# A change to a kernel

A Trainium2 kernel in raw Bass. Each change is traced through the code before it is run; then its result is given, and at the end why.

## The inputs

From the reference program:

~~~python
D_MODEL = 1024
BATCH = 1
SEQ = 1024
DEPTH = 1
MIX_WIDTH = D_MODEL
HG_HEADS = 4
HG_DK = 128
HG_DV = 128
HG_KEY_WIDTH = HG_HEADS * HG_DK
HG_VAL_WIDTH = HG_HEADS * HG_DV
HG_CHUNK = 64
ATT_HEADS = 8
ATT_KV_HEADS = 2
ATT_GROUP = ATT_HEADS // ATT_KV_HEADS
ATT_HD = 64
ATT_Q_WIDTH = ATT_HEADS * ATT_HD
ATT_KV_WIDTH = ATT_KV_HEADS * ATT_HD
WINDOW = 128
ATT_BLOCK = 128
HG_COLS = 2 * HG_KEY_WIDTH + 2 * HG_VAL_WIDTH
ATT_COLS = ATT_Q_WIDTH + 2 * ATT_KV_WIDTH
IN_COLS = HG_COLS + ATT_COLS
D_FF = 2816
CONV_W = 3
EPS = 1e-6
POOL_WINDOWS = (2, 4, 8, 16)
N_POOL_GROUPS = len(POOL_WINDOWS)
POOL_GROUP_DIM = D_MODEL // 8
POOL_W = N_POOL_GROUPS * POOL_GROUP_DIM
FOX_HEADS = 8
FOX_HEAD_DIM = 64
FOX_W = FOX_HEADS * FOX_HEAD_DIM
Q_BLOCK = 128
OFF_POOL = 0
OFF_Q = OFF_POOL + POOL_W
OFF_K = OFF_Q + FOX_W
OFF_V = OFF_K + FOX_W
OFF_F = OFF_V + FOX_W
OFF_GP = OFF_F + FOX_HEADS
OFF_GF = OFF_GP + D_MODEL
IN_W = OFF_GF + D_MODEL
N_MEM = 256
X_HEADS = 4
def setup_inputs(seed=0):
    out = dict(first_inputs(seed))
    for name, value in second_inputs(seed + 1).items():
        if name != "x":
            out[name + "_2"] = value
    return out
def setup_inputs(seed=0):
    import zlib
    import numpy as np
    out = dict(_drawn_inputs(seed))
    spreads = {}
    factors = {'b_attn': 3.208,
     'hg_norm_w': 4.715,
     'sinks': 8.0,
     'norm_ffn_w': 3.562,
     'conv_b': 4.933,
     'conv_b_2': 8.0}
    for name, (base, spread) in spreads.items():
        noise = np.random.default_rng([zlib.crc32(name.encode()), seed]).standard_normal(out[name].shape)
        drawn = base * np.exp(spread * noise) if base else spread * noise
        out[name] = __import__('jax').numpy.asarray(drawn.astype(out[name].dtype))
    for name, factor in factors.items():
        out[name] = (out[name] * factor).astype(out[name].dtype)
    return out
~~~

## The kernel

This version passes the check below. Parts that the changes do not touch are left out, as marked.

~~~python
from contextlib import ExitStack
import concourse.bass as bass
from concourse import mybir
F32 = mybir.dt.float32
F32R = mybir.dt.float32r
BF16 = mybir.dt.bfloat16
I32 = mybir.dt.int32
U8 = mybir.dt.uint8
ALU = mybir.AluOpType
ACT = mybir.ActivationFunctionType
AX = mybir.AxisListType
P = 128
T = 1024
D = 1024
KT = D // P
HALF = 512
CH = 256
DFF = 2816
FG = DFF // CH
NBLK = T // P
MEM = 256
EPS = 1e-6
NEG = -1e30
HG = 4
LEVELS = 7
HG_SCALE = 128 ** -0.5
PARAM_ROWS = [
# ... lines 28 to 34 left out
PCOL = {}
# ... lines 36 to 40 left out
N_CONSTS = 28
N_MASK_STEPS = 3
N_PARAM_DMAS = sum(len(r) for r in PARAM_ROWS)
def weight_segments(a):
    def tiles(w):
        return w.rearrange("o (k p) n -> p (o k) n", p=P)
# ... lines 47 to 84 left out
        for slot, _ in chunks:
            used[slot] += iters
    return out
def program(nc, a, out):
# ... lines 89 to 102 left out
    with ExitStack() as ctx:
# ... lines 104 to 114 left out
        UH, UHf = two_names("UH", [P, KT, T])
        UL, ULf = two_names("UL", [P, KT, T])
        raw = [sb(f"raw{s}", [P, 2048]) for s in range(2)]
        WH, WHf = two_names("WH", [P, 7680])
# ... lines 119 to 124 left out
        aL, aLf = two_names("aL", [P, 2, T])
        prm = sb("prm", [P, 4, P])
        both_ident = sb("both_ident", [P, 2 * P])
        ident, turned_ident = both_ident[:, 0:P], both_ident[:, P:2 * P]
        ones = sb("ones", [P, P])
# ... lines 130 to 132 left out
        small = sb("small", [P, 104])
        natural = sb("natural", [P, 32])
        eps, eps_squared = small[:, 0:1], small[:, 1:2]
        nsink = small[:, 8:16]
        lb = small[:, 16:20]
        omlb = small[:, 20:24]
        psink = small[:, 76:84]
        binv = small[:, 72:73]
        invt = small[:, 84:100]
        sm = small[:, 24:64]
        XTf = XT[:].rearrange("p k t -> p (k t)")
        PS = ctx.enter_context(nc.psum_tensor("PS", [P, 8, HALF], F32))
        def pair(n):
            return PS[:, 2 * n:2 * n + 2, :].rearrange("p b n -> p (b n)")
        def sc(at, n):
            return SC[:, at:at + n]
        def half(h):
            return slice(h * HALF, (h + 1) * HALF)
        def pc(name, j=0):
            t, at, _ = PCOL[name]
            return prm[:, t, at + j:at + j + 1]
        xres = dram("xres", (D, T))
        zq1 = dram("zq1", (HG * P, T))
        zf1 = dram("zf1", (HG * P, T))
# ... lines 157 to 166 left out
        mk = dram("mk", (512, MEM))
        mv = dram("mv", (MEM, 512))
# ... lines 169 to 173 left out
        consts_ready, masks_ready = sem("consts_ready"), sem("masks_ready")
# ... lines 175 to 191 left out
        class Stage:
# ... lines 193 to 197 left out
            def count(self, what, total):
                return counter(f"{type(self).__name__.lower()}_{what}", total)
# ... lines 200 to 205 left out
            def after(self, e, back=1):
                if self.index > back and not self.follows:
                    e.wait_ge(pe_stage, self.index - back)
                    e.wait_ge(act_stage, self.index - back)
                    e.wait_ge(dve_stage, self.index - back)
# ... lines 211 to 221 left out
            return (wh[slot][:].rearrange("p (k n) -> p k n", n=n), wl[slot][:].rearrange("p (k n) -> p k n", n=n))
        XN = XTf.rearrange("p (b n) -> p b n", b=NBLK)
# ... lines 224 to 239 stand in the diff
                self.e, self.b = c("half_sums0", 1), c("half_sums1", 7)
            def load(self, sp, q):
                sp.dma_start(XN[:, 2 * q:2 * q + 2, :], a["x"].rearrange("o (b p) n -> p (o b) n", p=P)[:, 2 * q:2 * q + 2, :])\
# ... lines 243 to 245 left out
            def turned(self, h, k):
                if h == 0:
                    return sc(k * HALF, HALF)
                return (aHf, aLf)[k // 4][:, k % 4 // 2, half(k % 2)]
            def keep(self, act, h):
                act.wait_ge(*self.raw_done(KT * (h + 1)))
                xs = xres.rearrange("(k p) t -> p k t", p=P)[:, :, half(h)]
                if h == 0:
                    act.dma_start(xs, sc(0, 4 * T).rearrange("p (k n) -> p k n", k=KT)).then_inc(self.stored[0].sem, 16)
# ... lines 255 to 264 stand in the diff
                for t, names in enumerate(PARAM_ROWS):
                    for name, n in names:
                        _, at, _ = PCOL[name]
                        if name == "conv_w_2a":
                            src = a["conv_w_2"].rearrange("o c (m p) -> (o c m) p", p=P)[0:88]
                        elif name == "conv_w_2b":
                            src = a["conv_w_2"].rearrange("o c (m p) -> (o c m) p", p=P)[88:132]
                        elif name == "conv_w":
                            src = a[name].rearrange("o c (m p) -> (o c m) p", p=P)
                        elif len(a[name].shape) == 1:
# ... lines 275 to 287 stand in the diff
                    act.activation(natural[:, 10 + j:10 + j + n], natural[:, j:j + n], ACT.Ln, bias=eps, scale=1.0 / D).then_inc(self.ln.sem, 1)
# ... lines 289 to 399 stand in the diff
                bound(dve.tensor_tensor(sm[:, 20:24], sm[:, 12:16], sm[:, 16:20], ALU.add), 4)
# ... lines 401 to 406 stand in the diff
                self.on_tensor, self.totals = on_tensor, [counter(name, (KT - 1) * (len(on_tensor) > 0)) for name in ("pooling_full", "pooling_hi")]
                self.phases, self.banks, self.y, self.residual, self.store = phases, banks, y, residual, store
                kinds = [kind for kind, _ in phases]
                n, split = len(phases), kinds[-1] in ("split", "turned")
# ... lines 411 to 413 left out
                self.sq, self.acc, self.sums = s("sq", KT * own), [counter(f"half_acc{h}", (KT - 1) * (own - ((h, 1) in on_tensor))) for h in range(2)], s("sums", n)
# ... lines 415 to 425 left out
            def between(self, pe, h, pos, k):
                if (h, pos, k) == (0, 0, KT - 1):
                    pe.wait_ge(*self.added(2 * KT))
                if (h, pos, k) == (0, 1, 0):
                    self.add_up_both(pe, 1)
            def buf(self, slot, h):
                return sc(slot * T + h * HALF, HALF)
            def beside(self, pe, h, slot, k):
                if (h, slot, k) == (0, 0, 5 if self.on_tensor else 2):
                    self.add_up(pe, 1, 0)
                if self.on_tensor and (h, slot) == (0, 1) and 1 <= k < 5:
                    self.total(pe, 1, (2 * k - 2, 2 * k - 1))
# ... lines 438 to 484 left out
            def squares(self, act, h, p, ks):
                for k in ks:
                    act.wait_ge(*self.xn[h](k + 1))
                    self.square(act, h, p, k, XT[:, k, half(h)])
# ... lines 489 to 513 left out
            def rstd(self, act, h, p):
                self.logarithm(act, h, p)
                self.root(act, h, p)
# ... lines 517 to 543 left out
            def keep(self, act, h):
                act.wait_ge(*self.xn[h](KT))
                act.dma_start(xres.rearrange("(k p) t -> p k t", p=P)[:, :, half(h)], XT[:, :, half(h)]).then_inc(self.stored[h].sem, 16)
# ... lines 547 to 551 left out
            def high(self, act, h, ks):
                for k in ks:
                    act.wait_ge(*self.u_ready[h](self.u0 + k + 1))
                    act.activation(UH[:, k, half(h)], self.weighted_input(h, k), ACT.Copy).then_inc(self.hi[h].sem, 1)
# ... lines 556 to 564 left out
            def low(self, dve, h, k):
                dve.wait_ge(*self.hi[h](k + 1))
                dve.tensor_tensor(UL[:, k, half(h)], self.weighted_input(h, k), UH[:, k, half(h)].bitcast(F32),
                                  ALU.subtract).then_inc(self.lo[h].sem, 1)
# ... lines 569 to 644 left out
        class FFN(Stage):
# ... lines 646 to 666 left out
            def count(self, what, total):
                return counter(self.SHARED.get(what, "ffn_" + what), total)
# ... lines 669 to 1259 left out
            def gpsimd(self, pool):
                def units(c):
                    order = self.unit_order(c)
                    def high(j):
# ... lines 1264 to 1269 left out
                    def low(j):
# ... lines 1271 to 1284 left out
                def rows(n):
# ... lines 1286 to 1293 left out
                    for j in range(5):
                        if j < 4:
                            cols = slice(j * HALF, (j + 1) * HALF)
                            pool.tensor_copy(wh[slot][:, cols], raw[n % 2][:, cols]).then_inc(self.rows_hi.sem, 1)
                        if j:
                            cols = slice((j - 1) * HALF, j * HALF)
                            pool.wait_ge(*self.rows_hi(4 * n + j))
                            ins = pool.tensor_tensor(wl[slot][:, cols], raw[n % 2][:, cols], wh[slot][:, cols].bitcast(F32), ALU.subtract)
                    ins.then_inc(self.rows_ready.sem, 1)
# ... lines 1303 to 1306 left out
            def held(self):
                return {self.SLOTS[n % 3]: self.chunk_done(n) for n in range(self.CHUNKS - 3, self.CHUNKS)}
        class First(Stage):
            follows = True
# ... lines 1311 to 1316 stand in the diff
            def __init__(self, name, enter):
                self.enter = enter
                super().__init__(name)
            @staticmethod
            def parts(what):
                return 1 if what in ("mk", "mv") else 4
            @staticmethod
            def beside(h):
                return range(8) if h < HG - 1 else (0, 1, 2, 3, 5)
            def setup(self):
# ... lines 1327 to 1335 stand in the diff
                for what, _, seg, pos in self.CHUNKS:
                    at += self.parts(what)
                    release(seg, pos, self.q_full, at, 0)
                self.m_full, self.m_hi, self.m_lo = c("half_acc1", KT), c("half_hi0", KT), c("half_lo0", KT)
# ... lines 1340 to 1370 left out
                self.es = c("join_res1", 16)
                self.wQ = [self.b, self.k, self.q, self.v]
# ... lines 1373 to 1379 stand in the diff
                return self.M[l % 2][:, 0:HALF]
            def upper(self, l):
                return self.M[l % 2][:, HALF:T]
            def first_tiles(self, pe):
                for h in range(2):
                    for pos in range(2):
                        if h == 0:
                            pe.wait_ge(w_ready[pos], use("in1_fq", pos, 0) + 2)
                        H, L = weights(pos, KT)
# ... lines 1389 to 1397 stand in the diff
                    slot = segments[seg][1][pos][0]
# ... lines 1399 to 1405 stand in the diff
                            tokens = (2 * part, 2 * part + 1)
                        elif what == "mv":
# ... lines 1408 to 1428 left out
                        mm.then_inc(self.q_full.sem, 1)
# ... lines 1430 to 1439 stand in the diff
                        tr = pe.transpose(self.memory_tile(k)[:, b * P:(b + 1) * P], MN[:, b, k * P:(k + 1) * P], ident[:])
                    tr.then_inc(self.m_full.sem, 1)
            def memory_tile(self, k):
                return PS[:, 2 + k % 6, 0:MEM]
            def sums(self, pe, h):
                pe.wait_ge(*self.sq(h + 1))
# ... lines 1446 to 1452 left out
                def c(t, n):
                    return t[:, n * P:(n + 1) * P]
# ... lines 1455 to 1501 left out
            SPREAD = 3
# ... lines 1503 to 1506 left out
            def turn_values(self, pe):
                pe.wait_ge(*self.vz_done)
# ... lines 1509 to 1511 left out
                mm.then_inc(self.wV_turned.sem, 1)
            def window(self, pe, products):
                def scores(u):
# ... lines 1515 to 1519 left out
                        pe.wait_ge(*self.pr(HG * 8))
# ... lines 1521 to 1527 stand in the diff
                        r, t = i // 2, i % 2
                        rows = slice(r * 64, (r + 1) * 64)
                        mm = pe.matmul(self.scores_at(u)[:, i * CH:i * CH + nk * P], self.wQ[2 * g + t][rows, b * P:(b + 1) * P],
                                       self.wK[g][rows, k0 * P:(k0 + nk) * P], start=True, stop=True)
                    mm.then_inc(self.s_full.sem, 1)
                def turn(u):
# ... lines 1534 to 1536 left out
                    for j in range(nk):
                        for i in range(4):
                            tr = pe.transpose(PS[:, 2 + j, i * P:(i + 1) * P], self.wP[u % 3][:, i * CH + j * P:i * CH + (j + 1) * P], ident[:])
                    tr.then_inc(self.pt_full.sem, 1)
# ... lines 1541 to 1580 left out
            def scalar(self, act):
                uses, stored = [0] * 4, {}
                battn = PCOL["b_attn"][1]
                def store(j, dst, z, name):
# ... lines 1585 to 1630 stand in the diff
                                    store(j, {"f": zf1, "g": zg1, "q": zq1, "a": aq1}[what][rows, :], z, what + str(f))
                                elif what == "v":
                                    store(j, vt[:, 2 * part - 2:2 * part + 2, i * CH:(i + 1) * CH], z.rearrange("p (t n) -> p t n", t=4), f"v{i}{part // 2}")
                                elif what == "mk":
                                    store(j, mk[i * CH:(i + 1) * CH, :].rearrange("(f p) n -> p f n", p=P), o.rearrange("p (f n) -> p f n", f=2), "mk")
                                elif what == "mv":
# ... lines 1637 to 1643 stand in the diff
                        act.wait_ge(*stored[name])
                    act.dma_start(dst, src).then_inc(loaded.sem, 16)
                def load_rows(dst, src, h, loaded, what):
# ... lines 1647 to 1655 left out
                for n in range(self.AHEAD):
                    if n == 1:
                        for k in range(KT):
                            act.wait_ge(*self.m_full(k + 1))
                            if k == 0:
                                act.wait_ge(*self.enter.stored[1](32))
# ... lines 1662 to 1674 left out
                def squares(h):
                    act.wait_ge(*self.oo(h + 1))
                    if h:
                        act.wait_ge(*self.o_stored(16 * h))
                    act.activation(self.o, pair(3), ACT.Square).then_inc(self.sq.sem, 1)
# ... lines 1680 to 1766 left out
                def turned(u):
# ... lines 1768 to 1774 left out
                def high(u):
                    g, b = u // 8, u % 8
                    act.wait_ge(*self.wo_full(u + 1))
                    act.activation(UH[:, 4 + 2 * g:6 + 2 * g, b * P:(b + 1) * P], PS[:, 6 + u % 2, 0:CH].rearrange("p (t n) -> p t n", t=2),
                                   ACT.Copy).then_inc(self.wo_hi.sem, 1)
                for t in range(16 + 4):
# ... lines 1781 to 1786 left out
                    if t in self.HEADS_AT:
                        h = self.HEADS_AT.index(t)
                        act.wait_ge(*self.o_loaded(16))
                        act.activation(UH[:, h, :], ULf[:, h, :], ACT.Copy).then_inc(self.o_hi.sem, 1)
                    if t == 1:
                        root(last)
                    if t == 4:
                        act.wait_ge(*self.n2(HG))
                        act.activation(UH[:, last, :], self.o, ACT.Copy).then_inc(self.hi.sem, 1)
# ... lines 1796 to 1803 left out
                        act.dma_start(ULf[:, 0:last, :], o1.rearrange("(k p) t -> p k t", p=P)).then_inc(self.o_loaded.sem, 16)
# ... lines 1805 to 1810 stand in the diff
                                             op0=ALU.mult, op1=ALU.subtract).then_inc(self.m_lo.sem, 1)
# ... lines 1812 to 1826 left out
                def head_step(h, p):
# ... lines 1828 to 1836 left out
                    def decayed(l):
                        m = 64 >> l
                        _, e1 = halves(self.E[l % 2], m)
                        _, q1 = halves(self.q, m)
                        k, e0 = (t.rearrange("p (i a g h m) -> p i a g h m", a=2, h=2, m=m, i=NBLK // 2) for t in (self.k, self.E[l % 2]))
                        low = self.lower(l).rearrange("p (i g h m) -> p i g h m", h=2, m=m, i=NBLK // 2)
# ... lines 1843 to 1904 left out
                    if p == 7:
                        dve.wait_ge(*self.kv(h + 1))
                        for n in range(NBLK - 1):
                            s0, s1 = slice(n * P, (n + 1) * P), slice((n + 1) * P, (n + 2) * P)
                            if n == 0:
                                dve.tensor_copy(self.S[:, s1], pair(3)[:, s0]).then_inc(self.st.sem, 1)
                            else:
                                dve.wait_ge(*self.st(h * 7 + n))
                                dve.scalar_tensor_tensor(out=self.S[:, s1], in0=self.S[:, s0], scalar=self.ends[:, n:n + 1],
                                                         in1=pair(3)[:, s0], op0=ALU.mult, op1=ALU.add).then_inc(self.st.sem, 1)
# ... lines 1915 to 1920 stand in the diff
                    nk = self.window_keys(u % 8)[1]
# ... lines 1922 to 1951 left out
                def low(u):
                    g, b = u // 8, u % 8
                    dve.wait_ge(*self.wo_hi(u + 1))
                    t = UL[:, 4 + 2 * g:6 + 2 * g, b * P:(b + 1) * P]
                    dve.tensor_tensor(t, PS[:, 6 + u % 2, 0:CH].rearrange("p (t n) -> p t n", t=2),
                                      UH[:, 4 + 2 * g:6 + 2 * g, b * P:(b + 1) * P].bitcast(F32), ALU.subtract).then_inc(self.wo_lo.sem, 1)
                last = HG - 1
                for t in range(16 + 4):
                    if t < 16:
# ... lines 1961 to 1966 stand in the diff
                        gated(last)
                    if t == 5:
                        dve.wait_ge(*self.hi(1))
                        dve.tensor_tensor(UL[:, last, :], self.o, UH[:, last, :].bitcast(F32), ALU.subtract).then_inc(self.lo.sem, 1)
                    if 0 <= t - 4 < 16:
                        low(t - 4)
                    if t - 1 in self.HEADS_AT:
                        h = self.HEADS_AT.index(t - 1)
                        dve.wait_ge(*self.o_hi(h + 1))
                        dve.tensor_tensor(UL[:, h, :], ULf[:, h, :], UH[:, h, :].bitcast(F32), ALU.subtract).then_inc(self.o_lo.sem, 1)
        class Second(Stage):
# ... lines 1978 to 1980 left out
            AHEAD = 3
# ... lines 1982 to 2298 left out
            def high(self, act, gs):
                for g in gs:
                    act.activation(UH[:, g, :], XTf[:, g * T:(g + 1) * T], ACT.Copy).then_inc(self.hi.sem, 1)
# ... lines 2302 to 2321 left out
                def done(ins):
                    n[0] += 1
                    ins.then_inc(self.pool_steps.sem, 1)
                    dve.wait_ge(*self.pool_steps(n[0]))
# ... lines 2326 to 2434 left out
                def high(k):
                    if k % 2 == 0:
                        act.wait_ge(*second.turned_loaded[1 + k // 2](16))
                    act.activation(UH[:, 4 + k, :], (aHf, aLf)[k // 2][:, k % 2, :], ACT.Copy).then_inc(second.hi.sem, 1)
# ... lines 2439 to 2452 left out
                def low(k):
                    dve.wait_ge(*second.hi(4 + k + 1))
                    dve.tensor_tensor(UL[:, 4 + k, :], (aHf, aLf)[k // 2][:, k % 2, :], UH[:, 4 + k, :].bitcast(F32), ALU.subtract).then_inc(second.lo.sem, 1)
# ... lines 2456 to 2694 left out
                def turned(g):
                    act.wait_ge(*self.pt_full(2 * g + 2))
                    if g >= 1:
                        act.wait_ge(*self.o_full(g))
                    act.activation(self.PT[g // 4][0], PS[:, 4, :], ACT.Copy).then_inc(self.pt0.sem, 1)
                def high(g):
                    act.wait_ge(*self.o_full(g + 1))
                    act.activation(UH[:, g % 4, half(g // 4)], PS[:, 7, :], ACT.Copy).then_inc(self.o_hi.sem, 1)
# ... lines 2703 to 2791 left out
                def turned(g):
                    dve.wait_ge(*self.pt_full(2 * g + 2))
                    if g >= 1:
                        dve.wait_ge(*self.o_full(g))
                    dve.tensor_copy(self.PT[g // 4][1], PS[:, 5, :]).then_inc(self.pt1.sem, 1)
                def low(g):
                    dve.wait_ge(*self.o_hi(g + 1))
                    dve.tensor_tensor(UL[:, g % 4, half(g // 4)], PS[:, 7, :], UH[:, g % 4, half(g // 4)].bitcast(F32),
                                      ALU.subtract).then_inc(self.o_lo.sem, 1)
# ... lines 2801 to 2902 left out
            def rstd(self, act, b):
                act.wait_ge(*self.sq(2 * b + 2))
                act.wait_ge(*self.ln(b + 4 if b < 4 else 2 * b + 1))
                act.activation(natural[:, 24 + b:25 + b], natural[:, 2 * b + 1:2 * b + 2], ACT.Ln, bias=natural[:, 16 + b:17 + b], scale=1.0 / D).then_inc(self.ln.sem, 1)
                act.wait_ge(*self.ln(b + 5 if b < 4 else 2 * b + 2))
                act.activation(natural[:, 16 + b:17 + b], natural[:, 24 + b:25 + b], ACT.Exp, scale=-0.5).then_inc(self.rstd_ready.sem, 1)
# ... lines 2909 to 2931 left out
        enter = Enter("enter")
        first = First("first", enter)
# ... lines 2934 to 3084 left out
~~~

## The check

Each version is built for the chip and then run in the instruction-level simulator with its race detector on. The run must end, and the outputs must be finite and agree with the reference within bounds. A version can fail by a data race, a semaphore race, a deadlock, NaN or inf, wrong values, a read of memory that it has not written, or a refusal by the build. The simulator fills memory that was never written with NaN and refuses most reads of bytes that still belong to an earlier tile. The race detector takes semaphore waits and drains, with what follows from them, as order. Queue order serves between TensorE's matmuls and transposes, except in the row-tile case below; on another engine it does not order a compute instruction's write after an earlier compute instruction's read, whatever the distance. It also counts as data races, when nothing orders them, two engines on one PSUM bank and 32-partition quadrant, reads included; two matmuls from different row tiles of one tiling mode into one bank and quadrant; and two Pool instructions in which different Q7 cores both read or both write the same 16 partitions, the cores being counted from each operand's start partition. A wait on an engine's compute instruction covers its earlier compute instructions. Most reads of SBUF or PSUM bytes last written under another tensor's name are refused, padding included.

## Change 1, to the kernel above

~~~diff
--- before.py
+++ after.py
@@ -224,16 +224,20 @@
         MN = sc(4 * T, 2 * T).rearrange("p (b n) -> p b n", b=2)
         PR = ULf[:, 7, half(1)]
         MJ = XN[:, 0, :]
+        RS = WHf[:, 3 * 2048:3 * 2048 + T]
         UM = tuple(t[:].rearrange("p a (b n) -> p (a b) n", n=MEM) for t in (aH, aL))
         mem_loaded = counter("attend_loaded1", 16)
         class Enter(Stage):
             def setup(self):
                 c = counter
-                self.prm_loaded, self.p_full, self.v = self.count("prm_loaded", 16 * (N_PARAM_DMAS + 2)), self.count("p_full", 1), self.count("v", 0)
+                self.prm_loaded, self.p_full, self.p_done = self.count("prm_loaded", 16 * (N_PARAM_DMAS + 1)), self.count("p_full", 1), c("half_ln1", 1)
+                self.mix_loaded, self.mix_full, self.mix_done = c("hgrn_v_loaded", 16), c("join_full", 1), c("half_u0", 1)
+                self.diagonal, self.rows_full, self.rows_done = c("half_sq1", NBLK), c("half_acc1", 1), c("half_rstd1", 2)
+                self.mix = sm[:, 32:40]
                 self.x_loaded = [c(f"project_z_stored{q}", 16) for q in range(4)]
-                self.sq, self.ln, self.rs = c("half_sq0", 10), c("half_ln0", 3), c("half_rstd0", 3)
-                self.raw_full, self.raw_done = c("join_full", 2 * KT), c("join_free", 2 * KT)
-                self.by_act, self.by_dve = c("half_u0", 4), c("half_u1", 6)
+                self.sq, self.ln, self.rs = c("half_sq0", 10), c("half_ln0", 2), c("half_rstd0", 2)
+                self.raw_done = c("join_free", 2 * KT)
+                self.by_dve = c("half_u1", 2)
                 self.x_full = c("half_acc0", 2 * KT)
                 self.hi, self.lo = [c(f"half_hi{h}", KT) for h in range(2)], [c(f"half_lo{h}", KT) for h in range(2)]
                 self.stored = [c(f"half_stored{h}", 16 + 16 * h) for h in range(2)]
@@ -255,10 +259,8 @@
                     return
                 for j, t in enumerate((aHf, aLf)):
                     act.dma_start(xs[:, 4 * j:4 * j + 4, :], t[:].rearrange("p a (b n) -> p (a b) n", b=2)).then_inc(self.stored[1].sem, 16)
-            def raw_bank(self, h, k):
-                return k % 4 if h == 0 else 1 + 2 * (k % 2)
             def bank(self, h, k):
-                return 4 + k % 4 if h == 0 else (5, 7, 1, 3, 5, 7, 5, 7)[k]
+                return ((1, 3, 5, 7, 1, 3, 5, 7), (5, 7, 1, 3, 5, 7, 5, 7))[h][k]
             def scalar(self, act):
                 prow = PR.rearrange("p (t n) -> p t n", t=4)
                 act.wait_ge(consts_ready, 1)
@@ -275,13 +277,13 @@
                             src = a[name].rearrange("(m p) -> m p", p=P)
                         else:
                             src = a[name].rearrange("o (m p) -> (o m) p", p=P)[0:n]
-                        act.dma_start(prow[at:at + n, t, :], src).then_inc(self.prm_loaded.sem, 16)
+                        act.dma_start(prow[at:at + n, t, :], src).then_inc((self.mix_loaded if name == "norm_mix_w" else self.prm_loaded).sem, 16)
                 act.dma_start(small[0:1, 64:72], a["sinks"]).then_inc(self.prm_loaded.sem, 16)
                 act.dma_start(small[0:8, 72:73], a["b_forget_2"].rearrange("o n -> n o")).then_inc(self.prm_loaded.sem, 16)
                 def square(x, j):
-                    if j >= 3:
-                        act.wait_ge(*self.sq(j - 2))
-                    unused = UHf[:, 2 * (j % 3):2 * (j % 3) + 2, half(1)]
+                    if j >= 2:
+                        act.wait_ge(*self.sq(j - 1))
+                    unused = UHf[:, 4 + 2 * (j % 2):6 + 2 * (j % 2), half(1)]
                     act.activation(unused, x.rearrange("p (a n) -> p a n", a=2), ACT.Square, accum_out=natural[:, j:j + 1]).then_inc(self.sq.sem, 1)
                 def rstd(g, j, n):
                     act.wait_ge(*self.sq(j + n))
@@ -289,111 +291,113 @@
                     act.wait_ge(*self.ln(g + 1))
                     act.activation(natural[:, 20 + j:20 + j + n], natural[:, 10 + j:10 + j + n], ACT.Exp, scale=-0.5).then_inc(self.rs.sem, 1)
                     act.wait_ge(*self.rs(g + 1))
-                act.wait_ge(consts_ready, N_CONSTS)
-                for h in range(2):
-                    for b in range(4 * h, 4 * h + 4):
+                def squares(bs):
+                    for b in bs:
                         if b % 2 == 0:
                             act.wait_ge(*self.x_loaded[b // 2](16))
                         square(XN[:, b, :], b)
-                    rstd(h, 4 * h, 4)
-                    act.wait_ge(*self.raw_full(KT * (h + 1)))
-                    for b in (4 * h + 2, 4 * h + 3):
-                        act.activation(XN[:, b, :], XN[:, b, :], ACT.Copy, scale=natural[:, 20 + b:21 + b]).then_inc(self.by_act.sem, 1)
-                    self.keep(act, h)
-                    for k in range(KT):
+                def high(h, ks):
+                    for k in ks:
                         act.wait_ge(*self.x_full(KT * h + k + 1))
-                        act.activation(UH[:, k, half(h)], PS[:, self.bank(h, k), :], ACT.Copy, scale=pc("norm_mix_w", k))\
+                        act.activation(UH[:, k, half(h)], PS[:, self.bank(h, k), :], ACT.Copy, scale=self.mix[:, k:k + 1])\
                            .then_inc(self.hi[h].sem, 1)
+                act.wait_ge(consts_ready, N_CONSTS)
+                act.wait_ge(*self.mix_done(1))
+                high(0, range(KT))
+                squares((0, 1))
+                self.keep(act, 0)
+                squares((2, 3))
+                high(1, (0, 1))
+                squares((4, 5))
+                high(1, (2, 3))
+                squares((6, 7))
+                rstd(0, 0, NBLK)
+                high(1, range(4, KT))
+                self.keep(act, 1)
                 act.wait_ge(*mem_loaded(16))
                 for b in range(2):
                     act.activation(MJ, MN[:, b, :], ACT.Square, accum_out=natural[:, 8 + b:9 + b]).then_inc(self.sq.sem, 1)
                     act.wait_ge(*self.sq(9 + b))
-                rstd(2, 8, 2)
+                rstd(1, 8, 2)
                 act.wait_ge(*self.b(3))
                 act.activation(sm[:, 12:20], sm[:, 4:12], ACT.Exp).then_inc(self.e.sem, 1)
-            def raw_tiles(self, pe, h, ks):
+            def tiles(self, pe, h, ks):
                 for k in ks:
                     if k == 0:
                         for q in (2 * h, 2 * h + 1):
                             pe.wait_ge(*self.x_loaded[q](16))
                     if h == 0 and k >= 4:
-                        pe.wait_ge(*self.raw_done(k - 3))
+                        pe.wait_ge(*self.lo[0](k - 3))
                     if h == 1:
-                        pe.wait_ge(*self.raw_done(KT + max(0, k - 1)))
-                    for b in range(4):
-                        tr = pe.transpose(PS[:, self.raw_bank(h, k), b * P:(b + 1) * P], XN[:, 4 * h + b, k * P:(k + 1) * P], ident[:])
-                    tr.then_inc(self.raw_full.sem, 1)
-            def scaled_tiles(self, pe, h, ks):
-                for k in ks:
-                    if k == 0:
-                        pe.wait_ge(*self.by_act(2 * h + 2))
-                        pe.wait_ge(*self.by_dve(2 * h + 2))
-                    if k >= 4:
-                        pe.wait_ge(*self.lo[h](k - 1 if (h, k // 2) == (1, 3) else k - 3))
+                        pe.wait_ge(*(self.lo[0](min(7 + k, KT)) if k < 4 else self.lo[1](k - 3 if k < 6 else k - 1)))
                     for b in range(4):
                         tr = pe.transpose(PS[:, self.bank(h, k), b * P:(b + 1) * P], XN[:, 4 * h + b, k * P:(k + 1) * P], ident[:])
                     tr.then_inc(self.x_full.sem, 1)
             def tensor(self, pe):
                 pe.wait_ge(consts_ready, N_CONSTS)
-                self.raw_tiles(pe, 0, range(KT))
-                pe.wait_ge(*self.prm_loaded(16 * (N_PARAM_DMAS + 2)))
+                pe.wait_ge(*self.mix_loaded(16))
+                pe.transpose(PS[:, 6, 0:KT], PR[0:KT, 0:P], ident[0:KT, 0:KT]).then_inc(self.mix_full.sem, 1)
+                self.tiles(pe, 0, range(KT))
+            def params(self, pe):
+                pe.wait_ge(*self.prm_loaded(16 * (N_PARAM_DMAS + 1)))
+                pe.wait_ge(*self.mix_done(1))
                 for t in range(4):
                     pe.transpose(PS[:, 6, t * P:(t + 1) * P], PR[:, t * P:(t + 1) * P], ident[:])
-                pe.matmul(PS[:, 7, 0:8], ones[0:1, :], small[0:1, 64:72], start=True, stop=True).then_inc(self.p_full.sem, 1)
-                self.raw_tiles(pe, 1, (0, 1))
-                self.scaled_tiles(pe, 0, range(KT))
-            def between(self, pe, pos, k):
-                if pos == 0 and k in (1, 3, 5):
-                    self.raw_tiles(pe, 1, (k + 1, k + 2))
-                if (pos, k) == (1, 1):
-                    self.scaled_tiles(pe, 1, range(4))
-                if (pos, k) == (1, 5):
-                    self.scaled_tiles(pe, 1, (4, 5))
-                if (pos, k) == (1, 7):
-                    self.scaled_tiles(pe, 1, (6, 7))
+                pe.matmul(PS[:, 4, 0:8], ones[0:1, :], small[0:1, 64:72], start=True, stop=True).then_inc(self.p_full.sem, 1)
+            def rows(self, pe):
+                pe.wait_ge(*self.diagonal(NBLK))
+                pe.wait_ge(*self.lo[1](KT))
+                for x in range(2):
+                    mm = pe.matmul(PS[:, 5 + 2 * x, :], ones[:], RS[:, half(x)], start=True, stop=True)
+                mm.then_inc(self.rows_full.sem, 1)
+            def between(self, pe, h, pos, k):
+                if (h, pos, k) == (0, 0, 3):
+                    self.tiles(pe, 1, (0, 1))
+                if (h, pos, k) == (0, 0, 4):
+                    self.params(pe)
+                if (h, pos, k) == (0, 0, 5):
+                    self.tiles(pe, 1, (2, 3))
+                if (h, pos, k) == (0, 1, 1):
+                    self.tiles(pe, 1, (4, 5))
+                if (h, pos, k) == (0, 1, 3):
+                    self.tiles(pe, 1, (6,))
+                if (h, pos, k) == (0, 1, 5):
+                    self.tiles(pe, 1, (7,))
+                if (h, pos, k) == (1, 0, 3):
+                    self.rows(pe)
             def vector(self, dve):
-                n = [0]
-                def done(ins):
-                    n[0] += 1
-                    ins.then_inc(self.v.sem, 1)
-                    dve.wait_ge(*self.v(n[0]))
+                def split(h, ks):
+                    for k in ks:
+                        dve.wait_ge(*self.x_full(KT * h + k + 1))
+                        dve.tensor_copy(self.turned(h, k), PS[:, self.bank(h, k), :]).then_inc(self.raw_done.sem, 1)
+                        dve.wait_ge(*self.hi[h](k + 1))
+                        dve.scalar_tensor_tensor(out=UL[:, k, half(h)], in0=PS[:, self.bank(h, k), :], scalar=self.mix[:, k:k + 1],
+                                                 in1=UH[:, k, half(h)].bitcast(F32), op0=ALU.mult, op1=ALU.subtract).then_inc(self.lo[h].sem, 1)
                 dve.wait_ge(consts_ready, N_CONSTS)
-                def raw(h, ks):
-                    for k in ks:
-                        if h == 1 and k == 0:
-                            dve.wait_ge(masks_ready, N_MASK_STEPS + 1)
-                        dve.wait_ge(*self.raw_full(KT * h + k + 1))
-                        dve.tensor_copy(self.turned(h, k), PS[:, self.raw_bank(h, k), :]).then_inc(self.raw_done.sem, 1)
-                def scale(h):
-                    dve.wait_ge(*self.rs(h + 1))
-                    for b in (4 * h, 4 * h + 1):
-                        dve.tensor_scalar(XN[:, b, :], XN[:, b, :], natural[:, 20 + b:21 + b], None, ALU.mult).then_inc(self.by_dve.sem, 1)
-                def low(h):
-                    for k in range(KT):
-                        dve.wait_ge(*self.hi[h](k + 1))
-                        dve.scalar_tensor_tensor(out=UL[:, k, half(h)], in0=PS[:, self.bank(h, k), :], scalar=pc("norm_mix_w", k),
-                                                 in1=UH[:, k, half(h)].bitcast(F32), op0=ALU.mult, op1=ALU.subtract).then_inc(self.lo[h].sem, 1)
-                raw(0, range(KT))
+                dve.wait_ge(*self.mix_full(1))
+                dve.tensor_copy(self.mix, PS[:, 6, 0:KT]).then_inc(self.mix_done.sem, 1)
+                dve.wait_ge(*self.mix_done(1))
+                split(0, range(KT))
+                dve.wait_ge(masks_ready, N_MASK_STEPS + 1)
+                split(1, (0, 1))
                 dve.wait_ge(*self.p_full(1))
-                done(dve.tensor_copy(prm[:].rearrange("p t n -> p (t n)"), PS[:, 6, :]))
-                dve.tensor_scalar(nsink, PS[:, 7, 0:8], -1.0, None, ALU.mult)
-                dve.tensor_scalar(psink, PS[:, 7, 0:8], 1.0, None, ALU.mult)
-                raw(1, (0, 1))
-                scale(0)
-                low(0)
-                raw(1, range(2, KT))
-                dve.wait_ge(*self.raw_full(2 * KT))
-                scale(1)
-                low(1)
+                dve.tensor_copy(prm[:].rearrange("p t n -> p (t n)"), PS[:, 6, :])
+                dve.tensor_scalar(nsink, PS[:, 4, 0:8], -1.0, None, ALU.mult)
+                dve.tensor_scalar(psink, PS[:, 4, 0:8], 1.0, None, ALU.mult).then_inc(self.p_done.sem, 1)
+                split(1, range(2, KT))
+                dve.wait_ge(*self.rs(1))
+                for b in range(NBLK):
+                    dve.tensor_scalar(RS[:, b * P:(b + 1) * P], ident[:], natural[:, 20 + b:21 + b], None, ALU.mult).then_inc(self.diagonal.sem, 1)
                 _, at, _ = PCOL["lb_logits"]
                 l0, l1 = prm[:, 0, at:at + 4], prm[:, 0, at + 4:at + 8]
                 def bound(ins, n):
                     ins.then_inc(self.b.sem, 1)
                     dve.wait_ge(*self.b(n))
+                dve.wait_ge(*self.p_done(1))
                 bound(dve.tensor_tensor(sm[:, 0:4], l0, l1, ALU.max), 1)
                 bound(dve.tensor_tensor(sm[:, 4:8], l0, sm[:, 0:4], ALU.subtract), 2)
                 bound(dve.tensor_tensor(sm[:, 8:12], l1, sm[:, 0:4], ALU.subtract), 3)
-                dve.wait_ge(*self.rs(3))
+                dve.wait_ge(*self.rs(2))
                 for b in range(2):
                     dve.tensor_scalar(MN[:, b, :], MN[:, b, :], natural[:, 28 + b:29 + b], None, ALU.mult).then_inc(self.by_dve.sem, 1)
                 dve.wait_ge(*self.e(1))
@@ -401,6 +405,9 @@
                 bound(dve.reciprocal(sm[:, 24:28], sm[:, 20:24]), 5)
                 bound(dve.tensor_tensor(lb, sm[:, 12:16], sm[:, 24:28], ALU.mult), 6)
                 bound(dve.tensor_tensor(omlb, sm[:, 16:20], sm[:, 24:28], ALU.mult), 7)
+                dve.wait_ge(*self.rows_full(1))
+                for x in range(2):
+                    dve.tensor_copy(RS[:, half(x)], PS[:, 5 + 2 * x, :]).then_inc(self.rows_done.sem, 1)
         class HalfNorm:
             def __init__(self, phases, banks, y=None, residual=None, store=False, on_tensor=(), kept=False):
                 self.kept = kept
@@ -1311,6 +1318,7 @@
             CHUNKS = (("v", 0, "in1_v_mk", 0), ("mk", 0, "in1_v_mk", 1), ("mk", 1, "mem", 0), ("mv", 0, "mem", 1), ("mv", 1, "mem_g", 0),
                       ("g", 0, "mem_g", 1), ("f", 1, "in1_fq2", 0), ("q", 1, "in1_fq2", 1), ("v", 1, "in1_vg2", 0), ("g", 1, "in1_vg2", 1),
                       ("a", 0, "in1_a_kv", 0), ("kv", 0, "in1_a_kv", 1), ("a", 1, "in1_a2", 0))
+            FEATURES = ("f", "q", "g", "a", "kv")
             AHEAD = 8
             STEPS = 9
             HEADS_AT = (9, 11, 13)
@@ -1327,9 +1335,28 @@
                 c = counter
                 n = sum(self.parts(what) for what, _, _, _ in self.CHUNKS)
                 self.n = n
-                self.h_full, self.h_done = c("project_full", 4), c("project_z_done", 4)
-                self.q_full, self.q_done = c("projecttokens_full", n), c("projecttokens_free", n)
+                self.tile_list = [(what, i, part) for what, i, _, _ in self.CHUNKS for part in range(self.parts(what))]
+                by_vector = [what in self.FEATURES for what, _, _ in self.tile_list]
+                by_scalar = [what != "q" for what, _, _ in self.tile_list]
+                self.h_full, self.h_scaled, self.h_done = c("project_full", 4), c("join_full", 4), c("project_z_done", 2)
+                self.q_full, self.q_done = c("projecttokens_full", n), c("projecttokens_free", sum(by_scalar))
+                self.q_scaled = c("projecttokens_scaled", sum(by_vector))
                 self.zst = [c(f"project_z_stored{j}", 16 * uses) for j, uses in enumerate((2, 2, 11, 10))]
+                self.scaled = [self.q_scaled(sum(by_vector[:m + 1])) for m in range(n)]
+                self.acted = [self.q_done(sum(by_scalar[:m + 1])) for m in range(n)]
+                self.freed = [self.scaled[m] if by_vector[m] else self.acted[m] for m in range(n)]
+                self.places, uses, tile = [], [1] * 4, 0
+                for m, (what, i, part) in enumerate(self.tile_list):
+                    if m < self.AHEAD:
+                        j = tile if tile < 4 else tile - 2
+                        z = sc(j * T, T)
+                    else:
+                        j, z = 2 + tile % 2, aLf[:, tile % 2, :]
+                    self.places.append((j, z, self.zst[j](16 * uses[j]) if part % 2 == 0 and uses[j] else None))
+                    if what in ("mk", "mv") or part % 2:
+                        tile += 1
+                        if what != "kv" or part == 1:
+                            uses[j] += 1
                 release("in1_fq", 0, self.h_full, 2, 0)
                 release("in1_fq", 1, self.h_full, 4, 0)
                 at = 0
@@ -1373,7 +1400,7 @@
                 self.wK = [self.KE, self.KET]
                 self.wV = self.E[0]
                 self.vz = aLf[:, 1, :]
-                self.vz_done = self.q_done(36)
+                self.vz_done = self.acted[self.tile_list.index(("kv", 0, 3))]
                 self.wP = [self.E[1], self.M[1], self.ST]
                 self.wPT = [[sc((3 + j) * T + i * HALF, HALF) for i in range(2)] for j in range(2)]
             def lower(self, l):
@@ -1389,9 +1416,12 @@
                         for k in range(KT):
                             if pos == 0:
                                 pe.wait_ge(*self.enter.lo[h](max(k + 1, 4) if h else k + 1))
+                            if (h, pos, k) == (0, 1, 0):
+                                pe.wait_ge(*self.enter.p_done(1))
+                            if (h, pos, k) == (1, 1, 0):
+                                pe.wait_ge(*self.enter.rows_done(2))
                             half_tiles(pe, H, L, (0, 1), k, KT, h, (4 * pos + h, 4 * pos + 2 + h), self.h_full if h else None)
-                            if h == 0:
-                                self.enter.between(pe, pos, k)
+                            self.enter.between(pe, h, pos, k)
             def products(self, pe):
                 n = 0
                 for what, _, seg, pos in self.CHUNKS:
@@ -1399,7 +1429,7 @@
                     pe.wait_ge(w_ready[slot], use(seg, pos, 0) + 2)
                     H, L = weights(slot, KT)
                     for part in range(self.parts(what)):
-                        pe.wait_ge(*(self.q_done(n - 1) if n >= 2 else self.h_done(1)))
+                        pe.wait_ge(*(self.freed[n - 2] if n >= 2 else self.h_scaled(1)))
                         bank = PS[:, n % 2, :]
                         tokens, u = (), (UH, UL)
                         if what == "v":
@@ -1430,10 +1460,10 @@
                         n += 1
                         yield
             def memory_tiles(self, pe):
-                pe.wait_ge(*self.enter.by_dve(6))
+                pe.wait_ge(*self.enter.by_dve(2))
                 for k in range(KT):
                     if k in (0, 2, 4):
-                        pe.wait_ge(*self.h_done(k // 2 + 2))
+                        pe.wait_ge(*self.h_scaled(k // 2 + 2))
                     if k >= 6:
                         pe.wait_ge(*self.m_lo(k - 5))
                     for b in range(2):
@@ -1521,7 +1551,8 @@
                     elif u <= self.SPREAD:
                         pe.wait_ge(*self.mx(u))
                     elif u == self.SPREAD + 1:
-                        pe.wait_ge(*self.q_done(self.n))
+                        pe.wait_ge(*self.freed[self.n - 2])
+                        pe.wait_ge(*self.freed[self.n - 1])
                     else:
                         pe.wait_ge(*self.mx(u - 1))
                     for i in range(4):
@@ -1585,46 +1616,44 @@
                     act.dma_start(dst, z).then_inc(self.zst[j].sem, 16)
                     uses[j] += 16
                     stored[name] = self.zst[j](uses[j])
-                for j, (z, func, scale) in enumerate(((zf1, ACT.Sigmoid, 1.0), (zf1, ACT.Sigmoid, 1.0), (zq1, ACT.Copy, HG_SCALE), (zq1, ACT.Copy, HG_SCALE))):
-                    if j == 0:
-                        act.wait_ge(*self.enter.stored[0](16))
-                    act.wait_ge(*self.h_full(j + 1))
-                    act.activation(sc(j * T, T), pair(j), func, scale=scale).then_inc(self.h_done.sem, 1)
-                    act.wait_ge(*self.h_done(j + 1))
+                for j, z in enumerate((zf1, zf1, zq1, zq1)):
+                    act.wait_ge(*self.h_scaled(j + 1))
+                    if j < 2:
+                        act.activation(sc(j * T, T), sc(j * T, T), ACT.Sigmoid).then_inc(self.h_done.sem, 1)
+                        act.wait_ge(*self.h_done(j + 1))
                     store(j, z[(j % 2) * P:(j % 2 + 1) * P, :], sc(j * T, T), "ffqq"[j] + str(j % 2))
                 def evacuations():
-                    n, tile = 0, 0
+                    n = 0
                     for what, i, seg, pos in self.CHUNKS:
                         for part in range(self.parts(what)):
-                            if n < self.AHEAD:
-                                j = tile if tile < 4 else tile - 2
-                                z = sc(j * T, T)
-                            else:
-                                j, z = 2 + tile % 2, aLf[:, tile % 2, :]
+                            j, z, emptied = self.places[n]
                             first = part % 2 == 0
-                            if first and uses[j]:
-                                act.wait_ge(*self.zst[j](uses[j]))
-                            if what == "a" and i == 1 and part == 2:
-                                act.wait_ge(*self.wV_turned(1))
-                            act.wait_ge(*self.q_full(n + 1))
                             o, ps = z[:, half(part % 2)], PS[:, n % 2, :]
                             f = 2 * i + part // 2
+                            if what in self.FEATURES:
+                                act.wait_ge(*self.scaled[n])
+                            else:
+                                if emptied:
+                                    act.wait_ge(*emptied)
+                                act.wait_ge(*self.q_full(n + 1))
                             if what == "f":
-                                e = act.activation(o, ps, ACT.Sigmoid)
+                                act.activation(o, o, ACT.Sigmoid).then_inc(self.q_done.sem, 1)
                             elif what == "g":
-                                e = act.activation(o, ps, ACT.Silu)
-                            elif what == "q":
-                                e = act.activation(o, ps, ACT.Copy, scale=HG_SCALE)
+                                act.activation(o, o, ACT.Silu).then_inc(self.q_done.sem, 1)
                             elif what == "a":
-                                e = act.activation(o, ps, ACT.Identity, bias=prm[:, 0, battn + f:battn + f + 1])
+                                act.activation(o, o, ACT.Identity, bias=prm[:, 0, battn + f:battn + f + 1]).then_inc(self.q_done.sem, 1)
                             elif what == "kv":
-                                e = act.activation(o, ps, ACT.Identity, bias=pc("b_attn", 4 + part // 2))
-                            else:
-                                e = act.activation(o, ps, ACT.Copy)
-                            e.then_inc(self.q_done.sem, 1)
+                                act.activation(o, o, ACT.Identity, bias=pc("b_attn", 4 + part // 2)).then_inc(self.q_done.sem, 1)
+                            elif what == "v":
+                                for y in range(2):
+                                    b = 2 * part + y
+                                    e = act.activation(o[:, y * CH:(y + 1) * CH], ps[:, y * CH:(y + 1) * CH], ACT.Copy, scale=natural[:, 20 + b:21 + b])
+                                e.then_inc(self.q_done.sem, 1)
+                            elif what != "q":
+                                act.activation(o, ps, ACT.Copy).then_inc(self.q_done.sem, 1)
                             n += 1
                             if what in ("mk", "mv") or not first:
-                                act.wait_ge(*self.q_done(n))
+                                act.wait_ge(*self.acted[n - 1])
                                 rows = slice(f * P, (f + 1) * P)
                                 vt = v1.rearrange("(t p) n -> p t n", p=P)
                                 if what in ("f", "g", "q", "a"):
@@ -1637,7 +1666,6 @@
                                     store(j, mv[:, i * CH:(i + 1) * CH].rearrange("(t p) n -> p t n", p=P), o.rearrange("p (t n) -> p t n", t=2), "mv")
                                 elif part == 1:
                                     store(j, ak1[:, :], z, "k")
-                                tile += 1
                             yield
                 def load(dst, src, loaded, *names):
                     for name in names:
@@ -1805,6 +1833,33 @@
             def columns(self, what, u):
                 return sm[:, what * 8 + (u % 2) * 4:what * 8 + (u % 2) * 4 + 4]
             def vector(self, dve):
+                dve.wait_ge(*self.enter.rows_done(2))
+                dve.wait_ge(*self.enter.stored[0](16))
+                for j in range(4):
+                    dve.wait_ge(*self.h_full(j + 1))
+                    if j < 2:
+                        dve.tensor_tensor(sc(j * T, T), pair(j), RS, ALU.mult).then_inc(self.h_scaled.sem, 1)
+                    else:
+                        dve.scalar_tensor_tensor(out=sc(j * T, T), in0=pair(j), scalar=HG_SCALE, in1=RS, op0=ALU.mult, op1=ALU.mult)\
+                           .then_inc(self.h_scaled.sem, 1)
+                def scaled_tiles():
+                    for n, (what, i, part) in enumerate(self.tile_list):
+                        if what in self.FEATURES:
+                            _, z, emptied = self.places[n]
+                            o, ps, r = z[:, half(part % 2)], PS[:, n % 2, :], RS[:, half(part % 2)]
+                            if emptied:
+                                dve.wait_ge(*emptied)
+                            if (what, i, part) == ("a", 1, 2):
+                                dve.wait_ge(*self.wV_turned(1))
+                            dve.wait_ge(*self.q_full(n + 1))
+                            if what == "q":
+                                dve.scalar_tensor_tensor(out=o, in0=ps, scalar=HG_SCALE, in1=r, op0=ALU.mult, op1=ALU.mult).then_inc(self.q_scaled.sem, 1)
+                            else:
+                                dve.tensor_tensor(o, ps, r, ALU.mult).then_inc(self.q_scaled.sem, 1)
+                        yield
+                scaled = scaled_tiles()
+                for n in range(self.AHEAD):
+                    next(scaled)
                 for k in range(KT):
                     dve.wait_ge(*self.m_hi(k + 1))
                     dve.scalar_tensor_tensor(out=UM[1][:, k, :], in0=self.memory_tile(k), scalar=pc("mem_g_2", k), in1=UM[0][:, k, :].bitcast(F32),
@@ -1915,6 +1970,8 @@
                 for h in range(HG):
                     for p in range(self.STEPS):
                         head_step(h, p)
+                        if p - 1 in self.beside(h):
+                            next(scaled)
                 band = bmask[:, 0:2, :].rearrange("p a n -> p (a n)")
                 def maximum(u):
                     g = u // 8
@@ -1961,6 +2018,8 @@
                         maximum(t)
                     if 0 <= t - 1 < 16:
                         divide(t - 1)
+                    if t < self.SPREAD:
+                        next(scaled)
                     if t == 2:
                         normed(last)
                     if t == 3:
~~~

### Trace

1. The diff, hunk by hunk.
- New view `RS` in `WHf`, columns 6144 to 7167.
- `Enter.setup`: new counters `p_done`, `mix_loaded`, `mix_full`, `mix_done`, `diagonal`, `rows_full`, `rows_done`; `mix = sm[:, 32:40]`.
- `raw_bank` goes; `bank` uses 1, 3, 5, 7 only.
- The `norm_mix_w` DMA moves to `mix_loaded`; `unused` moves to `UHf[:, 4:8, half(1)]`.
- `Enter.scalar`, `tensor`, `vector` are reordered: one transpose pass, `params` into banks 6 and 4, `rows` into banks 5 and 7.
- `First.setup`: `h_scaled`, `q_scaled`, `scaled`, `acted`, `freed`, `places`.
- `vz_done`, `first_tiles`, `products`, `memory_tiles`, `scores` get new waits.
- `First.scalar` works in place after VectorE scales; `First.vector` gains the scaling and three `next(scaled)` sites.

2. Counts. `prm_loaded`: N−1 parameter DMAs plus two gives N+1, as declared. `sq` 8+2=10, `ln` and `rs` 2, `by_dve` 2. The tile list has 4+4×1+8×4=40 entries: n=0..3 v, 4..7 mk/mv, 8..11 g, 12..15 f, 16..19 q, 20..23 v, 24..27 g, 28..31 a, 32..35 kv, 36..39 a. VectorE advances 8+3×8+5+3=40. `vz_done` is `acted[35]` = 36−4 = 32, since q no longer increments `q_done`. All agree.

3. The mix path. The transpose reads `PR[0:KT, 0:P]`, right only if `norm_mix_w` sits at table 0, row 0; `PARAM_ROWS` is left out. It writes bank 6, VectorE copies after `mix_full(1)`, ScalarE and VectorE wait `mix_done(1)`, and `params` waits `mix_done(1)` before overwriting bank 6. `params` reads the `norm_mix_w` rows under the earlier `mix_loaded(16)` wait. Nothing later writes `sm[:, 32:40]`: the `columns` users stay below column 32.

4. Do ScalarE and VectorE meet on a transpose bank? For tile (h=0, k=0), bank 1:
- TensorE: four transposes, `tr.then_inc(self.x_full.sem, 1)`, so `x_full`=1.
- ScalarE, `high`: `act.wait_ge(*self.x_full(KT * h + k + 1))`, then `act.activation(UH[:, k, half(h)], PS[:, self.bank(h, k), :], ...)` reads bank 1, 128 partitions.
- VectorE, `split`: `dve.wait_ge(*self.x_full(KT * h + k + 1))`, then `dve.tensor_copy(self.turned(h, k), PS[:, self.bank(h, k), :])` reads bank 1, 128 partitions.

The wait `dve.wait_ge(*self.hi[h](k + 1))` stands after that copy and guards only the `scalar_tensor_tensor`. Could another wait order the pair? Before `high(0, ...)` ScalarE waits `consts_ready` and `mix_done(1)`; `mix_done` comes from the VectorE copy issued before `split`, so it does not cover the `turned` copy. ScalarE waits on `raw_done` only in `keep`, after all eight `high(0, k)`. VectorE before its first copy waits `consts_ready`, `mix_full`, `mix_done`, `x_full(1)`, none raised by a ScalarE read of bank 1. The old code copied from `raw_bank` (0..3 for h=0) while ScalarE read banks 4..7, so the removed function carried the separation. The Trainium skill, PSUM — Partial Sum Buffer, states that two engines on one bank and quadrant at once collide even when both only read, and the check counts this as a data race. At k=3 (bank 7) the copy follows `hi[0](3)`, which covers ScalarE's k=2 only; at h=1, k=7 the same gap holds. Two unordered reads of one bank exist at all sixteen tiles, the first at bank 1.

5. Bank reuse by TensorE. h=0, k=4 (bank 1) waits `lo[0](1)`, which follows `hi` and VectorE's copy of k=0. h=1: k=0, bank 5, last user (0,6), `lo[0](7)`; k=1, bank 7, `lo[0](8)`; k=2,3 `lo[0](8)`; k=4, bank 5, `lo[1](1)`; k=5 `lo[1](2)`; k=6, bank 5, `lo[1](5)`; k=7 `lo[1](6)`. Each names the previous user.

6. Banks against `half_tiles`. h=0 uses (0,2) for pos 0, then (4,6) after `p_done(1)`, raised by the last of three VectorE reads, which covers the earlier two. h=1, pos 0 uses (1,3) after `lo[1](4)`, their last users being k=2,3. pos 1 uses (5,7) after `rows_done(2)`. `rows` waits `lo[1](8)`. These close.

7. A cycle in `Enter`? VectorE's `split(1,(0,1))` needs `hi[1](2)`; ScalarE reaches it after `keep(act, 0)`, needing `raw_done(8)`, already given. `p_full` comes at k=4, after tiles (0,1) at k=3. `rows` needs `diagonal(8)`, from `rs(1)`, which ScalarE raises before `high(1, 4..7)`. `rows_full` is awaited after `rs(2)` and `e(1)`, which need `keep(act, 1)` and `b(3)`, none behind TensorE's `rows`. No cycle.

8. `unused` against `high(1, 4..7)`: the last squares write `UHf[:, 4:8, half(1)]`; `rstd(0, 0, NBLK)` waits `sq(8)` before `high(1, range(4, KT))`. `high(1,(0..3))` writes other rows. `square` j waits `sq(j−1)`, the previous user of its slot. `UL[:, 7, half(1)]` overlays `PR`; its write follows `p_full(1)` on VectorE, so `params` has read it.

9. `MJ = XN[:, 0, :]` is written by ScalarE after `x_full(16)` and `sq(8)`, so all its readers are done.

10. `RS`. VectorE writes diag(rstd) blocks, TensorE sums them with `ones` (fp32, N=512, one bank each), VectorE overwrites after `rows_full(1)`, and `First.vector` waits `rows_done(2)`. Writer and readers use the name `WHf`. The last read is at n=39; whether a weight slot or attention buffer covers columns 6144..7167 in that span is decided in left-out lines. `two_names` and the slot layout are also left out.

11. `places`. `uses` starts at 1 for the four stores of `sc(j*T, T)`. `emptied` for n=0 is `zst[0](16)`; totals end at 2, 2, and 11/10 for the remaining 19 stores plus two. For q tiles the store follows `scaled[n]`. VectorE's write to `o` waits `emptied`; the kv part 2,3 tile is not stored and its buffer is guarded by `wV_turned(1)` at ("a",1,2). The `sc` writes wait `stored[0](16)`.

12. Cycles in `First`: the generator sites pair VectorE with TensorE's `products` and ScalarE's `evacuations`, whose call sites are left out. Any fault there comes long after step 4.

13. Weighing. Step 4 is certain on every schedule: nothing orders the VectorE `tensor_copy` and the ScalarE `activation` on bank 1 at the first tile, early in `Enter`. The open items (steps 3, 10, 12) rest on unseen lines; only a build refusal could come earlier, and no printed operand breaks a rule. The forecast is a PSUM bank data race between `split`'s copy and `high`'s read.

Verdict before the run: it fails with a data race (chance of passing: 4 in 100).

### Result

The version failed with a data race.

~~~text
PsumBankConflict: PSUM bank conflict (core 0): Activation READ(PS) and the earlier DVE READ(PS) both use PSUM bank 1, partitions 0-31, and nothing orders them: the earlier instruction is DVE instruction #2 and engine Activation is only synchronized with DVE instructions through #1.
Prior Instruction I-20662 : DVE TensorCopy wait:S[half_acc0]>=1 out=[dt.float32@SC_set:[[6144, 128], [1, 512]]] in=[dt.float32@PS_set+512:[[4096, 128], [1, 512]]]  update:S[join_free]++1
Current Instruction I-17690 : ACT Activation wait:S[half_acc0]>=1 out=[dt.float32r@UH_set:[[8192, 128], [1, 512]]] in=[dt.float32@PS_set+512:[[4096, 128], [1, 512]], 0, dt.float32@small_set+56:[[104, 128], [1, 1]], 0] func=ActivationFunctionType.Copy  update:S[half_hi0]++1
~~~

## Trying a fix

Step 4 found this fault: the Activation read of bank 1 is `high`'s, the DVE TensorCopy that raises `join_free` is `split`'s, and both wait only `half_acc0` >= 1. The repair must order each pair of reads; putting the `hi[h](k + 1)` wait before the copy does so at all sixteen tiles.

~~~diff
--- before.py
+++ after.py
@@ -370,6 +370,6 @@
                     for k in ks:
                         dve.wait_ge(*self.x_full(KT * h + k + 1))
+                        dve.wait_ge(*self.hi[h](k + 1))
                         dve.tensor_copy(self.turned(h, k), PS[:, self.bank(h, k), :]).then_inc(self.raw_done.sem, 1)
-                        dve.wait_ge(*self.hi[h](k + 1))
                         dve.scalar_tensor_tensor(out=UL[:, k, half(h)], in0=PS[:, self.bank(h, k), :], scalar=self.mix[:, k:k + 1],
                                                  in1=UH[:, k, half(h)].bitcast(F32), op0=ALU.mult, op1=ALU.subtract).then_inc(self.lo[h].sem, 1)
~~~

Every VectorE read of a tile's bank now follows ScalarE's read, and TensorE refills the bank only after `lo`. Counts stay the same. No cycle appears: `keep(act, 0)` needs `raw_done(8)`, whose `hi[0]` increments come before it on ScalarE, and `keep(act, 1)` stands after all of `high(1, ...)`. The remaining risk is a second fault behind the first, likely in the left-out owners of the `WHf` columns under `RS`, the row of `norm_mix_w`, or `natural`. A pass is more likely than not. Chance of passing: 73 in 100.

The patched version passed the check.

The pass confirms the cause and that no second fault in the left-out lines, which the forecast named as a risk, stops the simulator; the patched version was not run on a chip. The swap cures the fault. The `x_full` wait in `split` is now implied by `hi`. A `raw_done(KT * h + k + 1)` wait in `high` would be another place to mend.

## Why change 1 failed

The rule is in the Trainium skill, PSUM — Partial Sum Buffer: two engines on one bank and quadrant at once collide, reads against reads included. Before the change, raw and scaled tiles of h=0 lay in different banks; for h=1, `by_dve` ordered the shared ones, since VectorE scaled only after its raw copies.

A chip would be harmed (not run): by that page, colliding readers raise `PSUM_COLLISION` and mostly receive wrong data.

The trace in hindsight. Step 4 decided it: it named the pair, the bank and the `mix_done(1)` wait that does not reach the copy.

Step 5's closing sentence is loose: for h=1, k=2 and k=3 the wait `lo[0](8)` covers the previous users of banks 1 and 3, which are (0,4) and (0,5), but the count is that of (0,7). The reuse is still ordered.

Step 11 is right, though terse, in "11/10 for the remaining 19 stores plus two": the 19 are the generator's stores on j=2 and j=3, and the two are the initial stores there. The generator issues 21 stores: 22 tiles less the unstored second kv tile. Two go to j=0 and j=1, ten to j=2, nine to j=3, each after one initial store, giving 2, 2, 11, 10.

Steps 3, 10 and 12 rested on left-out lines: the row of `norm_mix_w`, the lifetime of `RS` in `WHf`, and the generator call sites. The patched version differs from the failing one only in `split`, so those doubts are settled for the simulator.

To carry over. When a change makes ScalarE and VectorE read the same PSUM bank and quadrant, as this merge of two passes does, check that semaphore waits, direct or through a chain, order one read after the other. The same holds for any two engines on one bank and quadrant, whether they read or write. Both waiting on the TensorE producer leaves the two reads unordered.
